# A change to a kernel

A Trainium2 kernel in raw Bass. Each change is traced through the code before it is run; then its result is given, and at the end why.

## The inputs

From the reference program:

~~~python
D_MODEL = 1024
BATCH = 1
SEQ = 256
DEPTH = 2
CHUNK = 64
GDN_HEADS = 8
GDN_DK = 128
GDN_DV = 128
GDN_CONV = 4
GDN_QK = GDN_HEADS * GDN_DK
GDN_V = GDN_HEADS * GDN_DV
GDN_IN = 2 * GDN_QK + 2 * GDN_V + 2 * GDN_HEADS
GDN_DT_MIN = 1e-3
GDN_DT_MAX = 1e-1
S5_GROUP = 16
S5_GROUPS = D_MODEL // S5_GROUP
S5_STATE = 64
S5_DT_MIN = 1e-3
S5_DT_MAX = 1e-1
D_FF = 11 * D_MODEL // 4
N_EXPERTS = 8
TOP_K = 2
D_FF_EXPERT = D_FF // 2
N_EVEN = (DEPTH + 1) // 2
N_ODD = DEPTH // 2
ALPHA = (2 * DEPTH) ** 0.25
BETA_INIT = (8 * DEPTH) ** -0.25
LN_EPS = 1e-5
NORM_EPS = 1e-6
DEPTH_2 = 1
PLE_DIM = 256
CONV_WIDTH = D_MODEL // 2
CONV_HEADS = 8
CONV_K = 3
SGU_WIDTH = D_MODEL // 2
SGU_HEADS = 8
SGU_HEAD_DIM = SGU_WIDTH // SGU_HEADS
CHUNK_2 = 128
MIX_WIDTH = CONV_WIDTH + SGU_WIDTH
IN_PROJ_WIDTH = 3 * CONV_WIDTH + 2 * SGU_WIDTH
N_GROUPS = 4
EXPERTS_PER_GROUP = 8
TOP_K_INNER = 2
D_EXPERT = D_MODEL // 2
EPS = 1e-6
_drawn_inputs = setup_inputs
def setup_inputs(seed=0):
    out = dict(first_inputs(seed))
    for name, value in second_inputs(seed + 1).items():
        if name != "x":
            out[name + "_2"] = value
    return out
def setup_inputs(seed=0):
    import zlib
    import numpy as np
    out = dict(_drawn_inputs(seed))
    spreads = {}
    factors = {'gdn_norm_g': 2.873,
     's5_lam_re': 8.0,
     's5_b_re': 3.083,
     's5_c_re': 3.142,
     'moe_b_router': 8.0,
     'g_sgu_2': 3.185,
     'b_group_2': 6.615,
     'b_router_2': 3.582,
     'g_ple_2': 7.891}
    for name, (base, spread) in spreads.items():
        noise = np.random.default_rng([zlib.crc32(name.encode()), seed]).standard_normal(out[name].shape)
        drawn = base * np.exp(spread * noise) if base else spread * noise
        out[name] = jnp.asarray(drawn.astype(out[name].dtype))
    for name, factor in factors.items():
        out[name] = (out[name] * factor).astype(out[name].dtype)
    return out
~~~

## The kernel

This version passes the check below. Parts that the changes do not touch are left out, as marked.

~~~python
from contextlib import ExitStack
from typing import NamedTuple
import numpy as np
import concourse.bass as bass
from concourse import mybir
F32 = mybir.dt.float32
F32R = mybir.dt.float32r
I32 = mybir.dt.int32
U32 = mybir.dt.uint32
ALU = mybir.AluOpType
ACT = mybir.ActivationFunctionType
AX = mybir.AxisListType
P = 128
SEQ, D = 256, 1024
HALVES, DC = SEQ // P, D // P
# ... lines 16 to 34 left out
UNIT = 4096
RING = 3
# ... lines 37 to 45 left out
        self.sem, self.n = sem, 0
# ... lines 47 to 50 left out
def program(nc, I, out, upto="all"):
    ctx = ExitStack()
    with ctx:
# ... lines 54 to 56 left out
        def sem(name):
            if name not in sems:
                sems[name] = ctx.enter_context(nc.semaphore(name))
            return sems[name]
# ... lines 61 to 71 left out
        psum = ctx.enter_context(nc.psum_tensor("psum", [P, 8, 512], F32))
        bank = [psum[:, i, :] for i in range(8)]
# ... lines 74 to 122 left out
        ring_r = sb("ring_r", [P, RING, UNIT], F32R)
        xT_r = sb("xT_r", [P, DC, SEQ], F32R)
# ... lines 125 to 138 left out
        s5_x_low = hid_low
        mix_high = rounded("mix_high", 0, 3, D)
        x2_low = rounded("x2_low", X2_AT, DC, SEQ)
# ... lines 142 to 145 left out
        SEL_AT = DC * P
# ... lines 147 to 149 left out
        sel_pair = rounded("sel_pair", SEL_AT, HALVES, 2 * P)
# ... lines 151 to 169 left out
        x1_high = xT_r.rearrange("p k t -> p (k t)").rearrange("p (h d) -> p h d", h=HALVES)
        x1_low = s5_in_high[:, 0:HALVES, :]
        x6_high, x6_low = x1_high, lnp_r
# ... lines 173 to 182 left out
        def mm(o, lhsT, rhs, start=True, stop=True, **kw):
            return nc.tensor.matmul(o, lhsT, rhs, start=start, stop=stop, **kw)
        TSTAGE = {0: 0, 1: 1, 2: 2, 4: 3, 5: 4, 6: 5}
        D_S5IN, D_GLU, D_WIN2, D_WOUT2, D_PLE, D_END = 0, 8, 24, 44, 52, 60
        WOUT2_ORDER = ((0, 0), (0, 1), (1, 0), (1, 1), (0, 2), (0, 3), (1, 2), (1, 3))
        def dn_place(p):
            if p < D_GLU:
                return U_S5IN + p // 4, p % 4
            if p < D_WIN2:
                return U_GLU + (p - D_GLU) // 4, p % 4
            if p < D_WOUT2:
                return U_WIN2 + (p - D_WIN2) // 4, p % 4
            if p < D_PLE:
                j, i = WOUT2_ORDER[p - D_WOUT2]
                return U_WOUT2 + j, i
            return U_PLE + 1 + (p - D_PLE) // 4, p % 4
        def dn_columns(p):
            return p < D_GLU or D_WIN2 <= p < D_WIN2 + 12
        def dn_piece(tile, p):
            u, i = dn_place(p)
            if p < D_GLU:
                return tile[:, u % RING, D * i:D * (i + 1)].rearrange("p (k n) -> p k n", k=DC)
            w = tile[:, u % RING, :].rearrange("p (k n) -> p k n", k=DC)
            return w[:, :, i * P:(i + 1) * P] if dn_columns(p) else w[:, 2 * i:2 * i + 2, :]
        def dn_buffer(p):
            t = s5_in_high if p < D_GLU else glu_high if p < D_WIN2 else mix_high if p < D_PLE else ple_high
            return t[:, p % 3, :].rearrange("p (k n) -> p k n", k=DC if dn_columns(p) else 2)
        def dn_high(act, p):
            if p < 3:
                act.wait_ge(sem(f"piece_loaded{p}"), 32)
            else:
                unit_ready(act, dn_place(p)[0])
            if p >= 3:
                act.wait_ge(sem("dense_used"), p - 2)
            act.activation(dn_buffer(p), dn_piece(ring, p), ACT.Copy).then_inc(sem("dense_high"), 1)
        def dn_low(v, p):
            v.wait_ge(sem("dense_high"), p + 1)
            v.tensor_tensor(dn_piece(ring_r, p), dn_piece(ring, p), dn_buffer(p).bitcast(F32), ALU.subtract)\
             .then_inc(sem("dense_low"), 1)
        def dn_columns_tensor(pe, p, o, xh, xlo):
            pe.wait_ge(sem("dense_low"), p + 1)
            wh_, wl_ = dn_buffer(p), dn_piece(ring_r, p)
            for k in range(DC):
                mm(o, wh_[:, k, :], xh[:, k, :], k == 0, False)
# ... lines 227 to 232 stand in the diff
            wh_, wl_ = dn_buffer(p), dn_piece(ring_r, p)
            for h in range(HALVES):
                t = slice(h * P, (h + 1) * P)
                for k in range(2):
                    kk = 2 * i + k
                    mm(o[h], xh[:, kk, t], wh_[:, k, :], kk == 0, False)
                    mm(o[h], xlo[:, kk, t], wh_[:, k, :], False, False)
                    ins = mm(o[h], xh[:, kk, t], wl_[:, k, :], False, kk == DC - 1)
            ins.then_inc(sem("dense_used"), 1)
        def norm_stats(v, n, y, h, j, ins):
            dve_link(v, ins)
            ins = v.bn_stats(stats[:, h, j, :], y[:, h, 512 * j:512 * j + 512])
            if j == 1:
                row_moments(v, n, h, ins)
        def row_sums(v, n, y, h):
            for j in range(2):
                ins = v.bn_stats(stats[:, h, j, :], y[:, h, 512 * j:512 * j + 512])
            row_moments(v, n, h, ins)
        def row_moments(v, n, h, ins):
            dve_link(v, ins)
            dve_link(v, v.bn_aggr(mv[:, h, :], stats[:, h, :, :].rearrange("p a b -> p (a b)")))
            if n >= 4:
                dve_link(v, v.scalar_tensor_tensor(mv[:, h, 1:2], mv[:, h, 0:1], mv[:, h, 0:1], mv[:, h, 1:2], ALU.mult, ALU.add))
            dve_link(v, v.tensor_scalar(rtmp[:, h, :], mv[:, h, 1:2], LN_EPS if n < 4 else NORM_EPS, None, ALU.add))
            v.reciprocal(rtmp[:, h, :], rtmp[:, h, :]).then_inc(sem("var_inv"), 1)
        def rows_at(n):
            return 4 * ROWS_WRITTEN.index(n)
        def norm_half(v, n, y, xn, h):
            if n < 4:
                quarters = (slice(0, 512), slice(512, 1024))
                if h == 0:
                    v.wait_ge(sem("lnp_loaded"), 32 * (n + 1))
                for f in quarters:
                    ins = v.scalar_tensor_tensor(xn[:, h, f], y[:, h, f], mv[:, h, 0:1], lnp[:, 0, f], ALU.subtract, ALU.mult)
                dve_link(v, ins)
                v.wait_ge(sem("rstd_ready"), 2 * n + h + 1)
                for f in quarters:
                    v.scalar_tensor_tensor(xn[:, h, f], xn[:, h, f], rstd[:, h, :], lnp[:, 1, f], ALU.mult, ALU.add)\
                     .then_inc(sem("rows_normed"), 1)
                return
            v.wait_ge(sem("rstd_ready"), 2 * n + h + 1)
            if n < 7:
# ... lines 275 to 298 left out
        def turn_tensor(pe, n, xn):
# ... lines 300 to 303 left out
            pe.wait_ge(sem("xT_ready"), 4 * (t + 1))
            if n in (0, 1):
                if n == 0:
                    awake(8, 4)
                pe.wait_ge(sem("xl_ready"), 4 * (n + 1))
# ... lines 309 to 321 left out
                ins.then_inc(sem("xT_ready"), 1)
# ... lines 323 to 333 left out
        S = cw(HEADS, P)
# ... lines 335 to 383 left out
        def gd_low(v, s):
            v.wait_ge(sem("gdn_high"), 1 + s + 1)
            v.tensor_tensor(gd_piece(ring_r, s), gd_piece(ring, s), gd_buffer(s).bitcast(F32), ALU.subtract)\
# ... lines 387 to 404 left out
        def awake(n, b):
            for _ in range(n):
                mm(bank[b][:, 0:P], ident, ident)
        def gdn_tensor(pe):
            for c in range(QKV):
# ... lines 410 to 412 left out
                wh_, wl_, o = gd_buffer(c), gd_piece(ring_r, c), bank[c % 4][:, 0:SEQ]
# ... lines 414 to 422 left out
            def z_piece(j, i):
                s = QKV + 4 * j + i
                gd_split(pe, s)
                wh_, wl_ = gd_buffer(s), gd_piece(ring_r, s)
# ... lines 427 to 574 left out
            def projected(h, j):
                unit_ready(pe, U_WOUT + j)
                pe.wait_ge(sem("ot_done"), 2 * h + 2)
                w = slot(U_WOUT + j).rearrange("p (k n) -> p k n", k=DC)
                for k in range(DC):
                    ins = mm(bank[4 + 2 * j + h][:, :], oT[:, k, h * P:(h + 1) * P], w[:, k, :], k == 0, k == DC - 1)
                ins.then_inc(sem("wout_ps"), 1)
            turned_out(0)
            projected(0, 0)
            turned_out(1)
            projected(0, 1)
            projected(1, 0)
            turn_half(pe, 0, xres, 0)
            projected(1, 1)
            awake(10, 4)
        def gdn_scalar(act):
# ... lines 591 to 681 left out
            for h in range(HALVES):
                norm_root(act, 0, h)
                turn_half_evacuate(act, 0, None, xT_r, h)
        def gdn_vector(v):
# ... lines 686 to 853 left out
            def x_low(h):
                for q in range(2):
                    o = (slice(None), slice(4 * q, 4 * q + 4), slice(h * P, (h + 1) * P))
                    v.wait_ge(sem("xT_ready"), 2 * h + q + 1)
                    v.tensor_tensor(xl[o], bank3(2 * h + q), xT_r[o].bitcast(F32), ALU.subtract).then_inc(sem("xl_ready"), 1)
# ... lines 859 to 940 left out
        def ffn_tensor(pe):
            for s, (kind, b, c) in enumerate(FF_ORDER[:FF_LAST]):
                pe.wait_ge(sem("ffn_split"), s + 1)
                wh_, wl_ = ff_buffer(s), ff_piece(ring_r, s)
# ... lines 945 to 956 left out
                else:
# ... lines 958 to 960 left out
                    for k in range(DC):
                        mm(o, wh_[:, k, :], xT_r[:, k, :], k == 0, False)
                        mm(o, wl_[:, k, :], xT_r[:, k, :], False, False)
                        ins = mm(o, wh_[:, k, :], xl[:, k, :], False, k == DC - 1)
                ins.then_inc(sem("ffn_used"), 1)
            for h in range(HALVES):
                t = slice(h * P, (h + 1) * P)
                for s in range(FF_LAST, FF_PIECES):
# ... lines 969 to 972 left out
                    wh_, wl_, hh, hl = ff_buffer(s), ff_piece(ring_r, s), ff_hh[:, f % 3, :], ff_hl[:, f % 3, :]
# ... lines 974 to 980 left out
        def ffn_scalar(act):
# ... lines 982 to 1020 left out
            for p in range(3):
                dn_high(act, D_S5IN + p)
            norm_scalar(act, 1)
            turn_evacuate(act, 1, None, xT_r)
# ... lines 1025 to 1030 left out
        def ffn_vector(v):
            for s in range(FF_PIECES + 5):
# ... lines 1033 to 1037 left out
                if s < FF_PIECES:
                    v.wait_ge(sem("ffn_high"), s + 1)
                    v.tensor_tensor(ff_piece(ring_r, s), ff_piece(ring, s), ff_buffer(s).bitcast(F32), ALU.subtract)\
# ... lines 1041 to 1047 left out
            for p in range(2):
                dn_low(v, D_S5IN + p)
# ... lines 1050 to 1056 left out
            for h in range(HALVES):
                for q in range(2):
                    o = (slice(None), slice(4 * q, 4 * q + 4), slice(h * P, (h + 1) * P))
                    v.wait_ge(sem("xT_ready"), 4 + 2 * h + q + 1)
                    v.tensor_tensor(s5_x_low[o], bank3(2 * h + q), xT_r[o].bitcast(F32), ALU.subtract)\
                     .then_inc(sem("xl_ready"), 1)
            dn_low(v, D_S5IN + 2)
# ... lines 1064 to 1218 left out
        def own_step(pe):
            for q in range(DC):
                for part, b in enumerate((bbar_r, bbar_i)):
                    for i in range(PQ):
                        ins = mm(own_all[32 * i:32 * i + 32, q // 4, q % 4, :, :], b[:, PQ * q + i, :],
                                 y_all[:, 0:STEP - 1, part, PQ * q + i, :], part == 0, part == 1, skip_group_check=True)
            ins.then_inc(sem("k0_ps"), 1)
        def s5_tensor(pe):
            def projected(c):
                if c >= 2:
                    pe.wait_ge(sem("s5_u_done"), c - 1)
                dn_columns_tensor(pe, D_S5IN + c, bank[c % 2][:, 0:SEQ], xT_r, s5_x_low)
            def driven(q):
                pe.wait_ge(sem("s5_u_done"), q + 1)
                if q >= 1:
                    pe.wait_ge(sem("s5_pre"), q)
                for ri in range(2):
                    for s in range(STEP):
                        for i in range(PQ):
                            r = slice(32 * i, 32 * i + 32)
                            ins = mm(s5_in()[:, i, ri, :],
                                     bt[r, q, 2 * s + ri, :], uT[r, q, s::STEP], s == 0, s == STEP - 1)
                ins.then_inc(sem("s5_in_ps"), 1)
            def read_out(z):
                if z == 0:
                    pe.wait_ge(sem("k0_done"), PQ * (STEP - 1))
                    pe.wait_ge(sem("s5_pool"), 5)
                if z >= 2:
                    pe.wait_ge(sem("s5_gelu"), 2 * (z - 1))
                yb = bank[6 + z % 2][:, 0:SEQ].rearrange("p (n s) -> p n s", s=STEP)
                u = uT[:, z, :].rearrange("p (n s) -> p n s", s=STEP)
                mm(yb[:, :, STEP - 1], d_diag[:, z, :], u[:, :, STEP - 1], True, False, skip_group_check=True)
                for n in range(STEP - 1):
                    mm(yb[:, :, n:STEP - 1], k_own[n][:, z, :], u[:, :, 0:STEP - 1 - n], False, False, skip_group_check=True)
                pe.wait_ge(sem("s5_post"), z + 1)
                for part, y in enumerate((y_re, y_im)):
                    hh = rotb[z % 2][:, 4 + part, :, :]
                    for i in range(PQ):
                        mm(yb[32 * i:32 * i + 32, :, STEP - 1], y[0][:, PQ * z + i, :], hh[:, i, :], False, part == 1,
                           skip_group_check=True)
                    for n in range(STEP - 1):
                        for i in range(PQ):
# ... lines 1261 to 1267 stand in the diff
                projected(2 * q + 2)
            projected(DC - 1)
            for q in range(3, DC):
                driven(q)
                read_out(q - 3)
            pe.wait_ge(sem("ln_scaled"), 1)
            for m in range(2):
                for k in range(DC):
                    mm(bank[0][:, EXPERTS * m:EXPERTS * (m + 1)], ones, w_ln[:, m, k, :], k == 0, k == DC - 1)
            for z in range(DC - 3, DC):
                read_out(z)
            def turned(h, q):
                pe.wait_ge(sem("glu_summed"), 2 * q + h + 1)
                for c in range(4):
                    ins = pe.transpose(bank[2 * q + h][:, c * P:(c + 1) * P],
                                       xres[:, h, 512 * q + c * P:512 * q + (c + 1) * P], ident)
                ins.then_inc(sem("turned"), 1)
            def logits(h, q):
                pe.wait_ge(sem("xT_ready"), 4 * TSTAGE[2] + 2 * q + h + 1)
                for k in range(4 * q, 4 * q + 4):
                    ins = mm(bank[h][:, 0:EXPERTS], sums_T[:, k, h * P:(h + 1) * P], w_ln[:, 0, k, :], k == 0, k == DC - 1)
                if q == 1:
                    ins.then_inc(sem("logits_ps"), 1)
            def last_rows(h):
                t = slice(h * P, (h + 1) * P)
                for i in range(1, 4):
                    p = D_GLU + 12 + i
                    if h == 0:
                        pe.wait_ge(sem("dense_low"), p + 1)
                    wh_, wl_ = dn_buffer(p), dn_piece(ring_r, p)
                    for k in range(2):
                        kk = 2 * i + k
                        mm(bank[6 + h][:, :], xT_r[:, kk, t], wh_[:, k, :], False, False)
                        mm(bank[6 + h][:, :], hid_low[:, kk, t], wh_[:, k, :], False, False)
                        ins = mm(bank[6 + h][:, :], xT_r[:, kk, t], wl_[:, k, :], False, kk == DC - 1)
                ins.then_inc(sem("dense_used"), 1 + h)
            pe.wait_ge(sem("s5_gelu"), 2 * DC)
            pe.wait_ge(sem("ln_scaled"), 2)
            for j in range(4):
                for i in range(4 if j < 3 else 1):
                    pe.wait_ge(sem("hid_split"), 2 * i + 2)
                    dn_rows_tensor(pe, D_GLU + 4 * j + i, (bank[2 * j][:, :], bank[2 * j + 1][:, :]), xT_r, hid_low)
# ... lines 1310 to 1319 left out
            awake(6, 4)
        def s5_scalar(act):
            act.wait_ge(sem("xl_ready"), 8)
# ... lines 1323 to 1333 left out
            for c in range(DC):
# ... lines 1335 to 1341 left out
                if c + 3 < DC:
                    dn_high(act, D_S5IN + c + 3)
                act.wait_ge(sem("dense_used"), D_S5IN + c + 1)
                act.activation(uT[:, c, :], bank[c % 2][:, 0:SEQ], ACT.Copy).then_inc(sem("s5_u_done"), 1)
            for q in range(DC):
# ... lines 1347 to 1354 left out
                act.activation(xT_r[:, q, :], y, ACT.Gelu).then_inc(sem("s5_gelu"), 1)
# ... lines 1356 to 1359 left out
            def gate(j, h):
                act.wait_ge(sem("dense_used"), D_GLU + (8, 14 + 2 * h)[j])
# ... lines 1362 to 1366 left out
                act.activation(sums_T[:, 4 * q:4 * q + 4, h * P:(h + 1) * P], bank3(2 * q + h), ACT.Copy).then_inc(sem("xT_ready"), 1)
# ... lines 1368 to 1371 left out
            for p in range(D_GLU + 11, D_WIN2):
# ... lines 1373 to 1395 left out
        def s5_vector(v):
# ... lines 1397 to 1430 left out
            dn_low(v, D_S5IN + 3)
# ... lines 1432 to 1435 left out
            for q in range(DC + 2):
                if q < DC:
                    turned_in(q)
                for c in (2 * q + 4, 2 * q + 5):
                    if c < DC:
                        dn_low(v, D_S5IN + c)
# ... lines 1442 to 1493 left out
        def hid_split(v, z):
            v.wait_ge(sem("s5_gelu"), 2 * z + 2)
            v.tensor_tensor(hid_low[:, z, :], s5_hid[:, z, :], xT_r[:, z, :].bitcast(F32), ALU.subtract)\
# ... lines 1497 to 1574 left out
        def m1_pe_names(e):
            even, more = e % 2 == 0, e % 2 == 1 and e < LAST_EXPERT
            if e < 0:
                return ["x0", "x1", "x2", "x3"]
            if e == EXPERTS:
                return ["c0", "c2", "c1", "c3"]
            return (["g0a", "g0b"] + (["c0", "c1", "c2", "c3"] if even and e > 0 else [])
                    + ["u0a", "u0b", "g1a", "g1b", "t0", "u1a", "u1b", "d0a", "d0b", "g2a", "g2b", "t1"]
                    + (["st"] if even else []) + ["u2a", "u2b"] + (["gs"] if even else [])
                    + (["x0", "x1", "x2"] if more else []) + ["d1a", "t2", "d1b"] + (["x3"] if more else []) + ["d2a", "d2b"])
# ... lines 1585 to 1632 left out
        def pair_bank(i, first):
            return bank[(2, 3, 6, 7 if first else 2)[i]]
        def moe1_tensor(pe):
            rank_tensor(pe, 0, mask1, EXPERTS)
            step, actd, dved = sem("m1_pe"), sem("m1_act"), sem("m1_dve")
            def dispatch(i, first=False):
                o = pair_bank(i, first)
                for c in range(2):
                    d = slice((2 * i + c) * P, (2 * i + c + 1) * P)
                    for h in range(HALVES):
                        mm(o[:, 2 * P * c:2 * P * (c + 1)], x1_high[:, h, d], sel_pair[:, h, :], h == 0, False)
                        ins = mm(o[:, 2 * P * c:2 * P * (c + 1)], x1_low[:, h, d], sel_pair[:, h, :], False, h == HALVES - 1)
# ... lines 1645 to 1650 left out
                    for o in range(2):
                        t = selT_pair[:, o, P * (i // 2):P * (i // 2) + P]
                        mm(combine_bank(i), t, OUT_HIGH[o][:, d], o == 0, False)
                        ins = mm(combine_bank(i), t, OUT_LOW[o][:, d], False, o == 1)
                    ins.then_inc(step, 1)
            def three(o, ah, al, home, cols, first, last):
                h, l = wh[home][:, cols], wl[home][:, cols]
                mm(o, ah, h, first, False)
                mm(o, al, h, False, False)
                return mm(o, ah, l, False, last)
            def up(e, name, o):
                n = FF_BLOCKS[int(name[1])] * P
                slots = slice(P * (e % 2), P * (e % 2) + P)
                for ab in range(2):
                    i = 2 * M1_STREAM.index(name) + ab
                    pe.wait_ge(sem("m1_split"), NH * e + i + 1)
                    for k in range(DC // 2):
                        kk = DC // 2 * ab + k
                        ins = three(o[:, 0:n], xeh[:, kk, slots], xel[:, kk, slots], half_home(e, i), slice(n * k, n * k + n),
                                    kk == 0, kk == DC - 1)
                    ins.then_inc(step, 1)
            def turn(e, b, o):
                pe.wait_ge(dved, M1_DVE[e, f"h{b}"])
                for c in range(FF_BLOCKS[b]):
                    ins = pe.transpose(o[:, c * P:(c + 1) * P], e_hid[:, c * P:(c + 1) * P], ident)
                ins.then_inc(step, 1)
            def down(e, b, ab):
                i = 2 * M1_STREAM.index(f"d{b}") + ab
                pe.wait_ge(sem("m1_split"), NH * e + i + 1)
                for c in range(half_size(i) // D):
                    cc = 2 * ab + c
                    for n in range(2):
                        ins = three(bank[4 + n][:, :], hth[:, b % 2, cc, :], htl[:, b % 2, cc, :], half_home(e, i),
                                    slice(D * c + 512 * n, D * c + 512 * n + 512),
                                    b == 0 and cc == 0, b == 2 and cc == FF_BLOCKS[2] - 1)
                ins.then_inc(step, 1)
            def down_last():
                i = 2 * M1_STREAM.index("d2")
                pe.wait_ge(sem("m1_split"), NH * LAST_EXPERT + i + 2)
                for n in range(2):
                    for cc in range(FF_BLOCKS[2]):
                        ins = three(bank[4 + n][:, :], hth[:, 0, cc, :], htl[:, 0, cc, :], half_home(LAST_EXPERT, i + cc // 2),
# ... lines 1693 to 1702 stand in the diff
                if even:
                    pe.wait_ge(dved, M1_DVE[e - 1, "xl3"])
                up(e, "g0", bank[0])
                if e > 0:
                    pe.wait_ge(dved, M1_DVE[e, "ol1"])
                    if even:
                        combine()
                up(e, "u0", bank[1])
                if not even:
                    pe.wait_ge(actd, M1_ACT[e - 1, "gs"])
                up(e, "g1", bank[2])
                if not even:
                    pe.wait_ge(actd, M1_ACT[e - 1, "st"])
                elif e > 0:
                    pe.wait_ge(dved, M1_DVE[e, "c3"])
                turn(e, 0, bank[6])
                up(e, "u1", bank[3])
                pe.wait_ge(dved, M1_DVE[e, "tl0"])
                down(e, 0, 0)
                down(e, 0, 1)
                up(e, "g2", bank[0])
                turn(e, 1, bank[7])
                if even:
                    for o in range(2):
                        for h in range(HALVES):
                            ins = pe.transpose(bank[6][:, SEQ * o + P * h:SEQ * o + P * (h + 1)],
                                               sel_pair[:, h, P * o:P * (o + 1)].bitcast(F32), ident)
                    ins.then_inc(step, 1)
                up(e, "u2", bank[1])
                if even:
                    if e == 0:
                        pe.wait_ge(sem("mask_ready"), 2)
                    for o in range(2):
                        for h in range(HALVES):
                            ins = mm(bank[2][:, o:o + 1], sel_pair[:, h, P * o:P * (o + 1)].bitcast(F32), gate1[:, e + o, h:h + 1],
                                     h == 0, h == HALVES - 1)
                    ins.then_inc(step, 1)
                if more:
                    pe.wait_ge(dved, M1_DVE[e, "s3"])
                    for i in range(3):
                        dispatch(i)
                pe.wait_ge(dved, M1_DVE[e, "tl1"])
# ... lines 1745 to 1756 left out
        def moe1_scalar(act):
            step, ped, dved = sem("m1_act"), sem("m1_pe"), sem("m1_dve")
            def high(e, *halves):
                for i in halves:
                    split_high(act, e, i)
            def gathered(e, i):
                act.wait_ge(ped, M1_PE[e, f"x{i}"])
                act.activation(xeh[:, 2 * i:2 * i + 2, :], pair_bank(i, e < 0).rearrange("p (k t) -> p k t", k=2), ACT.Copy)\
# ... lines 1765 to 1786 left out
            for h in range(HALVES):
                act.wait_ge(sem("rows_normed"), rows_at(2) + 2 * h + 2)
                act.activation(x1_high[:, h, :], xres[:, h, :], ACT.Copy).then_inc(sem("rows_high"), 1)
            top2_scalar(act, 0)
            high(0, 2)
            for i in range(4):
                gathered(-1, i)
            high(0, 3)
            for e in range(EXPERTS):
                even, more = e % 2 == 0, e % 2 == 1 and e < LAST_EXPERT
                if e > 0:
                    outputs(e)
                    high(e, 3)
                high(e, 4, 5)
                silu(e, 0)
                high(e, 6, 7, 8)
                turned(e, 0)
                high(e, 9)
                silu(e, 1)
                high(e, 10, 11, 12, 13, 14)
                turned(e, 1)
                high(e, 15)
# ... lines 1809 to 1812 left out
                high(e, 16, 17)
# ... lines 1814 to 1820 left out
                if e < LAST_EXPERT:
                    high(e + 1, 0, 1)
                    if more:
                        gathered(e, 3)
                    high(e + 1, 2)
# ... lines 1826 to 1836 left out
        def moe1_vector(v):
# ... lines 1838 to 1840 left out
            def low_rows(h):
                v.wait_ge(sem("rows_high"), h + 1)
                v.tensor_tensor(x1_low[:, h, :], xres[:, h, :], x1_high[:, h, :].bitcast(F32), ALU.subtract)\
# ... lines 1844 to 1863 left out
            def selected(pair):
                for o in range(2):
                    for h in range(HALVES):
                        v.tensor_scalar(sel_pair[:, h, P * o:P * (o + 1)], iota, rank1[:, 2 * pair + o, h:h + 1], None, ALU.is_equal)\
                         .then_inc(step, 1)
            def gathered(e, i):
                v.wait_ge(actd, M1_ACT[e, f"xh{i}"])
                v.tensor_tensor(xel[:, 2 * i:2 * i + 2, :], pair_bank(i, e < 0).rearrange("p (k t) -> p k t", k=2),
# ... lines 1872 to 1979 left out
        def m2_pe_names(g):
            even, more = g % 2 == 0, g % 2 == 1 and g < LAST_PACK
            if g < 0:
                return ["x0", "x1", "x2", "x3"]
            if g == PACKS:
                return ["c0", "c2", "c1", "c3"]
            return (["k0", "k1"] + (["c0", "c1", "c2", "c3"] if g > 0 else []) + [f"k{i}" for i in range(2, DC)]
                    + (["st", "gs"] if even else []) + (["x0", "x1", "x2", "x3"] if more else []) + ["t", "d0", "d1", "d2", "d3"])
# ... lines 1988 to 2013 left out
        def moe2_tensor(pe):
# ... lines 2015 to 2018 left out
            def dispatch(i, first=False):
                o = packs_bank(i, first)
                for c in range(2):
                    d = slice((2 * i + c) * P, (2 * i + c + 1) * P)
                    for h in range(HALVES):
                        mm(o[:, 2 * P * c:2 * P * (c + 1)], x6_high[:, h, d], sel_pair[:, h, :], h == 0, False)
                        ins = mm(o[:, 2 * P * c:2 * P * (c + 1)], x6_low[:, h, d], sel_pair[:, h, :], False, h == HALVES - 1)
# ... lines 2026 to 2069 left out
            for g in range(PACKS):
# ... lines 2071 to 2086 left out
                if even:
                    for o in range(2):
                        for h in range(HALVES):
                            ins = pe.transpose(bank[3][:, SEQ * o + P * h:SEQ * o + P * (h + 1)],
                                               sel_pair[:, h, P * o:P * (o + 1)].bitcast(F32), ident)
# ... lines 2092 to 2096 left out
                    for o in range(2):
                        for e in range(PACK):
                            for h in range(HALVES):
                                s0 = P * o + SLOTS2 * e
                                ins = mm(bank[6][SLOTS2 * e:SLOTS2 * (e + 1), o:o + 1], sel_pair[:, h, s0:s0 + SLOTS2].bitcast(F32),
# ... lines 2102 to 2130 left out
        def moe2_scalar(act):
            act.wait_ge(sem("logits_ps"), 2 * HALVES)
            for h in range(HALVES):
                act.wait_ge(sem("rstd_ready"), 2 * 5 + h + 1)
                act.activation(x6_high[:, h, :], xres[:, h, :], ACT.Copy, scale=rstd[:, h, :]).then_inc(sem("rows_high"), 1)
# ... lines 2136 to 2180 left out
        def moe2_vector(v):
# ... lines 2182 to 2205 left out
            for h in range(HALVES):
                v.wait_ge(sem("rows_high"), HALVES + h + 1)
# ... lines 2208 to 2215 left out
            def selected(pair):
                for h in range(HALVES):
                    o = sel_pair[:, h, :].rearrange("p (o e s) -> p o e s", o=2, e=PACK)
# ... lines 2219 to 2265 left out
        OVER_X = ((x1_high.bitcast(F32), x1_low.bitcast(F32)), (x6_high.bitcast(F32), x6_low.bitcast(F32)), (x6_high.bitcast(F32), x6_low.bitcast(F32)))
# ... lines 2267 to 2388 left out
                        y = OVER_SUM[n][:, i // 2, 512 * (i % 2):512 * (i % 2) + 512]
                        ins = v.tensor_tensor(y, y, bank[i][:, :], ALU.add)
                    ins.then_inc(step, 1)
                over_wait(v, n, OVER_EXPERTS[n], 0)
                if n == 1:
                    overflow_vector(v, 2)
        mw = Carver(work, moe_end, WORK)
        NC2 = CW // P
        zT = mw(NC2, SEQ + CONV2_TAPS - 1)
        cT = mw(NC2, SEQ)
        ycT = mw(NC2, SEQ)
        ug = mw(HALVES, CW)
        vg = mw(HALVES, CW)
        wsT = mw(SGU_HEADS, P)
        g_sgu = mw(CW)
        r_diag = mw(HALVES, P)
        r_cols, r_cols2 = mw(SEQ), mw(SEQ)
        vst = mw(HALVES, 6)
        vmv = mw(HALVES, 2)
        vrs = mw(HALVES, 1)
        SD = CW // SGU_HEADS
        w_ple = work[:, X2_AT:X2_AT + 2 * D].rearrange("p (k n) -> p k n", k=2)
        pT = front[:, PT_AT:].rearrange("p (k t) -> p k t", k=2)
        ple_whole = work[:, 0:DC * SEQ].rearrange("p (k t) -> p k t", k=DC)
        x2_whole = work[:, X2_AT:X2_AT + DC * SEQ].rearrange("p (k t) -> p k t", k=DC)
        assert X2_AT + 3 * DC * SEQ <= moe_end and s5_tmp_at == S5_TMP, (moe_end, s5_tmp_at)
        assert mw.at <= EXTRA_AT, mw.at
        ple_g = [ug[:, i, :] for i in range(2)]
        ple_t = vg.rearrange("p a b -> p (a b)")[:, 0:512]
        def x2_round(act, n):
            t = TSTAGE[n]
            for h in range(HALVES):
                for q in range(2):
                    o = (slice(None), slice(4 * q, 4 * q + 4), slice(h * P, (h + 1) * P))
                    act.wait_ge(sem("xT_ready"), 4 * t + 2 * h + q + 1)
                    act.activation(xT_r[o], x2_whole[o], ACT.Copy).then_inc(sem("x_rounded"), 1)
        def x2_split(v, n, *halves):
            m = 0 if n == 4 else 1
            for h in halves or range(HALVES):
                for q in range(2):
                    o = (slice(None), slice(4 * q, 4 * q + 4), slice(h * P, (h + 1) * P))
                    v.wait_ge(sem("x_rounded"), 10 * m + 2 * h + q + 1)
# ... lines 2431 to 2438 stand in the diff
                    pe.wait_ge(sem("mix2_operand"), HALVES)
                    for h in range(HALVES):
                        ins = mm(bank[6][:, h * P:(h + 1) * P], ones, r_diag[:, h, :])
                    ins.then_inc(sem("side_ps"), 1)
            for j in range(2):
                if j == 1:
                    pe.wait_ge(sem("c_done"), NC2)
                o = tuple(bank[6 + h if j == 0 else h][:, :] for h in range(HALVES))
                if j == 0:
                    pe.wait_ge(sem("side_kept"), 2)
                for i in range(4):
                    dn_rows_tensor(pe, D_WIN2 + 12 + 4 * j + i, o, xT_r, x2_low)
            def mixed():
                pe.wait_ge(sem("z2_done"), NC2)
                pe.wait_ge(sem("mix2_operand"), HALVES + 1)
                for h in range(HALVES):
                    pe.wait_ge(sem("v_normed"), h + 1)
                    for e in range(SGU_HEADS):
                        ins = mm(bank[2 + h][:, SD * e:SD * (e + 1)], wsT[:, e, :], vg[:, h, SD * e:SD * (e + 1)])
                    ins.then_inc(sem("mixed_ps"), 1)
            def gates_turned():
                pe.wait_ge(sem("gelu2_done"), 2 * HALVES)
                for h in range(HALVES):
                    pe.wait_ge(sem("ysgu_done"), h + 1)
                    for c in range(NC2):
                        ins = pe.transpose(bank[h][:, c * P:(c + 1) * P], vg[:, h, c * P:(c + 1) * P], ident)
                    ins.then_inc(sem("ys_ps"), 1)
            pe.wait_ge(sem("x_split"), 4 + NC2)
            for p, (j, i) in enumerate(WOUT2_ORDER):
                if p == 2:
                    mixed()
                    pe.wait_ge(sem("gelu2_done"), HALVES)
                if p == 3:
                    gates_turned()
                if p == 4:
                    pe.wait_ge(sem("x_split"), 8 + HALVES)
                if p < 6:
                    dn_rows_tensor(pe, D_WOUT2 + p, (bank[4 + 2 * j][:, :], bank[5 + 2 * j][:, :]), y2_high, y2_low)
            def last_rows(h):
                t = slice(h * P, (h + 1) * P)
                for p in (6, 7):
                    if h == 0:
                        pe.wait_ge(sem("dense_low"), D_WOUT2 + p + 1)
                    wh_, wl_, i = dn_buffer(D_WOUT2 + p), dn_piece(ring_r, D_WOUT2 + p), WOUT2_ORDER[p][1]
# ... lines 2483 to 2487 left out
                ins.then_inc(sem("dense_used"), 1)
# ... lines 2489 to 2496 left out
                pe.wait_ge(sem("xT_ready"), 4 * TSTAGE[5] + 2 * q + h + 1)
# ... lines 2498 to 2516 left out
        def mix2_scalar(act):
            mix2_loads(act)
            for c in range(NC2):
                dn_high(act, D_WIN2 + 3 + c)
                if c == 0:
                    norm_scalar(act, 4)
                act.wait_ge(sem("dense_used"), D_WIN2 + 2 * (c // 2) + 2)
                act.activation(cT[:, c, :], bank[c // 2][:, SEQ * (c % 2):SEQ * (c % 2) + SEQ], ACT.Copy).then_inc(sem("c_done"), 1)
            for p in range(D_WIN2 + 7, D_WIN2 + 17):
                dn_high(act, p)
            for c in range(NC2):
                act.wait_ge(sem("conv2_done"), c + 1)
                act.activation(y2_high[:, c, :], ycT[:, c, :], ACT.Copy).then_inc(sem("x_rounded"), 1)
            dn_high(act, D_WIN2 + 17)
            dn_high(act, D_WIN2 + 18)
            for j in range(2):
                for h in range(HALVES):
                    act.wait_ge(sem("dense_used"), D_WIN2 + 16 + 4 * j)
                    act.activation((ug, vg)[j][:, h, :], bank[6 + h if j == 0 else h][:, :], ACT.Gelu_apprx_tanh,
                                   scale=rstd[:, h, :]).then_inc(sem("gelu2_done"), 1)
                if j == 0:
                    for p in (D_WIN2 + 19, D_WOUT2, D_WOUT2 + 1):
# ... lines 2539 to 2544 left out
            for h in range(HALVES):
                act.wait_ge(sem("ys_ps"), h + 1)
                act.activation(y2_high[:, NC2:, h * P:(h + 1) * P], bank3(h), ACT.Copy).then_inc(sem("x_rounded"), 1)
# ... lines 2548 to 2550 left out
        def mix2_vector(v):
            for h in range(HALVES):
                row_sums(v, 4, xres, h)
            dn_low(v, D_WIN2 + 3)
# ... lines 2555 to 2560 left out
            for p in range(D_WIN2 + 4, D_WIN2 + 8):
# ... lines 2562 to 2566 left out
            for c in range(NC2):
                dn_low(v, D_WIN2 + 8 + c)
# ... lines 2569 to 2571 left out
                v.wait_ge(sem("dense_used"), D_WIN2 + NC2 + 2 * (c // 2) + 2)
                v.tensor_tensor(zT[:, c, CONV2_TAPS - 1:], cT[:, c, :], bank[2 + c // 2][:, SEQ * (c % 2):SEQ * (c % 2) + SEQ],
                                ALU.mult).then_inc(sem("z2_done"), 1)
            v.wait_ge(sem("z2_done"), NC2)
            for c in range(NC2):
                dn_low(v, D_WIN2 + 12 + c)
# ... lines 2578 to 2582 left out
                v.wait_ge(sem("dense_used"), D_WIN2 + 2 * NC2 + 2 * (c // 2) + 2)
                v.tensor_tensor(ycT[:, c, :], ycT[:, c, :], bank[4 + c // 2][:, SEQ * (c % 2):SEQ * (c % 2) + SEQ], ALU.mult)\
                 .then_inc(sem("conv2_done"), 1)
            dn_low(v, D_WIN2 + 16)
            for c in range(NC2):
                v.wait_ge(sem("x_rounded"), 4 + c + 1)
                v.tensor_tensor(y2_low[:, c, :], ycT[:, c, :], y2_high[:, c, :].bitcast(F32), ALU.subtract).then_inc(sem("x_split"), 1)
            for p in (D_WIN2 + 17, D_WIN2 + 18, D_WIN2 + 19, D_WOUT2, D_WOUT2 + 1):
# ... lines 2591 to 2609 left out
            for h in range(HALVES):
                v.wait_ge(sem("x_rounded"), 8 + h + 1)
                v.tensor_tensor(y2_low[:, NC2:, h * P:(h + 1) * P], bank3(h), y2_high[:, NC2:, h * P:(h + 1) * P].bitcast(F32),
# ... lines 2613 to 2615 left out
            def summed(h, j):
                v.wait_ge(sem("dense_used"), D_WOUT2 + 6 + (h + 1) * j)
# ... lines 2618 to 2625 left out
                                bc(g_cols[:, 1, 4 * q:4 * q + 4], 2, P), ALU.mult).then_inc(sem("xT_ready"), 1)
# ... lines 2627 to 2652 left out
        def sums_tensor(pe):
# ... lines 2654 to 2659 left out
            awake(12, 0)
# ... lines 2661 to 2664 left out
                                bc(g_cols[:, 2, 4 * (i % 2):4 * (i % 2) + 4], 2, P), ALU.mult).then_inc(sem("xT_ready"), 1)
        def sums_round(act):
            for m, i in enumerate(QUARTERS):
                act.wait_ge(sem("xT_ready"), 4 * TSTAGE[6] + m + 1)
                act.activation(quarter(xT_r, i), quarter(ple_whole, i), ACT.Copy).then_inc(sem("x_rounded"), 1)
        def sums_split(v):
            for m, i in enumerate(QUARTERS):
                v.wait_ge(sem("x_rounded"), 10 + m + 1)
                v.tensor_tensor(quarter(ple_low, i), quarter(ple_whole, i), quarter(xT_r, i).bitcast(F32), ALU.subtract)\
                 .then_inc(sem("x_split"), 1)
        def ple_tensor(pe):
            pe.wait_ge(sem("x_split"), 14)
            for p in range(5):
                j = p // 4
                dn_rows_tensor(pe, D_PLE + p, (bank[4 + 2 * j][:, :], bank[5 + 2 * j][:, :]), xT_r, ple_low)
            for h in range(HALVES):
                t = slice(h * P, (h + 1) * P)
                for i in range(1, 4):
                    p = D_PLE + 4 + i
                    if h == 0:
                        pe.wait_ge(sem("dense_low"), p + 1)
                    wh_, wl_ = dn_buffer(p), dn_piece(ring_r, p)
                    for k in range(2):
                        kk = 2 * i + k
                        mm(bank[6 + h][:, :], xT_r[:, kk, t], wh_[:, k, :], False, False)
                        mm(bank[6 + h][:, :], ple_low[:, kk, t], wh_[:, k, :], False, False)
                        ins = mm(bank[6 + h][:, :], xT_r[:, kk, t], wl_[:, k, :], False, kk == DC - 1)
                ins.then_inc(sem("dense_used"), 1)
        PLE_MULS = (1, 3, 5, 6)
        def ple_scalar(act):
# ... lines 2695 to 2697 left out
            def gate(i):
                act.wait_ge(sem("dense_used"), D_PLE + (4, 4, 6, 7)[i])
# ... lines 2700 to 2722 left out
        def ple_vector(v):
            v.wait_ge(sem("dense_low"), D_PLE + 2)
# ... lines 2725 to 2754 left out
        def _(sp):
# ... lines 2756 to 2760 left out
            def released(u):
# ... lines 2762 to 2772 left out
                elif u < U_GLU:
                    sp.wait_ge(sem("dense_used"), D_S5IN + 4 * (u - U_S5IN + 1))
                elif u < U_MOE1:
                    sp.wait_ge(sem("dense_used"), D_GLU + 4 * (u - U_GLU + 1))
                elif u < U_WIN2:
                    sp.wait_ge(sem("m1_split"), 2 * (u - U_MOE1 + 1))
                elif u < U_WOUT2:
                    sp.wait_ge(sem("dense_used"), D_WIN2 + 4 * (u - U_WIN2 + 1))
                elif u < U_MOE2:
                    sp.wait_ge(sem("dense_used"), D_WOUT2 + 6 + 2 * (u - U_WOUT2))
# ... lines 2783 to 2855 left out
            if LAST >= 6:
                sp.wait_ge(sem("dense_used"), D_WOUT2)
# ... lines 2858 to 2861 left out
                sp.wait_ge(sem("x_split"), 8 + HALVES)
                for n in (4, 5):
                    pack_load(n)
                for n in (7, 8):
                    released(M2_RING[n])
                    pack_load(n)
                sp.wait_ge(sem("rank_ps"), 2)
                pack_load(LAST_HOME, slice(0, PT_AT))
                sp.wait_ge(sem("side_kept"), 2 + 4)
                pack_load(LAST_HOME, slice(PT_AT, UNIT))
                for n in range(HOMES2, UNITS2):
                    unit_read(n - HOMES2)
                    pack_load(n)
                overflow_sync(sp, 1)
            if LAST >= 7:
                for u in (U_PLE + 1, U_PLE + 2):
                    home = [i for i in M2_RING if M2_RING[i] % RING == u % RING][0]
                    unit_read(max(n for n in range(UNITS2) if n % HOMES2 == home))
                    dense(u, U_PLE)
            nst = {1: 0, 2: 1, 3: 2, 4: 4, 5: 5, 6: 6, 7: 7}[LAST]
            src = xn if LAST == 7 else xres
            if LAST == 7:
                for h in range(HALVES):
                    sp.wait_ge(sem("ple_sig"), 5 + h)
                    sp.dma_start(out[h, :, 0:512], xn[:, h, 0:512]).then_inc(sem("stored"), 16)
                for h in range(HALVES):
                    sp.wait_ge(sem("rows_normed"), rows_at(7) + h + 1)
                    sp.dma_start(out[h, :, 512:], xn[:, h, 512:]).then_inc(sem("stored"), 16)
            for h in range(HALVES if LAST < 7 else 0):
                sp.wait_ge(sem("rows_normed"), rows_at(nst) + 2 * h + 2)
                sp.dma_start(out[h], src[:, h, :]).then_inc(sem("stored"), 16)
            sp.wait_ge(sem("stored"), 16 * STORES)
        @block.tensor
        def _(pe):
            gdn_tensor(pe)
            turn_tensor(pe, 0, xres)
            phase_end(pe, 1)
            if LAST >= 2:
                ffn_tensor(pe)
                own_step(pe)
                awake(16, 4)
                turn_half(pe, 1, xres, 0)
# ... lines 2904 to 2910 stand in the diff
                moe1_tensor(pe)
                overflow_tensor(pe, 0)
                awake(24, 0)
# ... lines 2914 to 2920 stand in the diff
            if LAST >= 6:
                moe2_tensor(pe)
                sums_tensor(pe)
            if LAST >= 7:
                ple_tensor(pe)
        @block.scalar
        def _(act):
            gdn_scalar(act)
            phase_end(act, 1)
            if LAST >= 2:
                ffn_scalar(act)
            if LAST >= 3:
                s5_scalar(act)
            if LAST >= 4:
                moe1_scalar(act)
                overflow_scalar(act, 0)
                for p in range(D_WIN2, D_WIN2 + 3):
                    dn_high(act, p)
                norm_scalar(act, 3)
                x2_round(act, 4)
                phase_end(act, 4)
            if LAST >= 5:
                mix2_scalar(act)
            if LAST >= 6:
                moe2_scalar(act)
                overflow_scalar(act, 1)
                for p in range(D_PLE, D_PLE + 2):
                    dn_high(act, p)
                sums_round(act)
                dn_high(act, D_PLE + 2)
            if LAST >= 7:
                ple_scalar(act)
        @block.vector
        def _(v):
            gdn_vector(v)
            phase_end(v, 1)
            if LAST >= 2:
                ffn_vector(v)
            if LAST >= 3:
                s5_vector(v)
            if LAST >= 4:
                flag = moe1_vector(v)
# ... lines 2963 to 2979 left out
        def _(g):
# ... lines 2981 to 2984 left out
            if LAST >= 4:
                for p in range(D_WIN2, D_WIN2 + 3):
# ... lines 2987 to 2999 left out
    I = {name: nc.dram_tensor(name, a.shape, F32, kind="ExternalInput").ap() for name, a in arrays.items()}
# ... lines 3001 to 3106 left out
~~~

## The check

Each version is built for the chip and then run in the instruction-level simulator with its race detector on. The run must end, and the outputs must be finite and agree with the reference within bounds. A version can fail by a data race, a semaphore race, a deadlock, NaN or inf, wrong values, a read of memory that it has not written, or a refusal by the build. The simulator fills memory that was never written with NaN and refuses most reads of bytes that still belong to an earlier tile.

## Change 1, to the kernel above

~~~diff
--- before.py
+++ after.py
@@ -227,6 +227,15 @@
                 mm(o, wl_[:, k, :], xh[:, k, :], False, False)
                 ins = mm(o, wh_[:, k, :], xlo[:, k, :], False, k == DC - 1)
             ins.then_inc(sem("dense_used"), 1)
+        def dn_columns_high(pe, p, o, xh):
+            pe.wait_ge(sem("dense_low"), p + 1)
+            for k in range(DC):
+                mm(o, dn_buffer(p)[:, k, :], xh[:, k, :], k == 0, False, skip_group_check=True)
+                mm(o, dn_piece(ring_r, p)[:, k, :], xh[:, k, :], False, False, skip_group_check=True)
+        def dn_columns_rest(pe, p, o, xlo):
+            for k in range(DC):
+                ins = mm(o, dn_buffer(p)[:, k, :], xlo[:, k, :], False, k == DC - 1, skip_group_check=True)
+            ins.then_inc(sem("dense_used"), 1)
         def dn_rows_tensor(pe, p, o, xh, xlo):
             pe.wait_ge(sem("dense_low"), p + 1)
             i = dn_place(p)[1]
@@ -1261,7 +1270,10 @@
                             ins = mm(yb[32 * i:32 * i + 32, 1:, n], y[n + 1][:, PQ * z + i, :], hh[:, i, 0:NSTEP - 1], False, part == 1,
                                      skip_group_check=True)
                 ins.then_inc(sem("s5_y_ps"), 1)
-            projected(0)
+            pe.wait_ge(sem("xl_ready"), 4 + 1)
+            dn_columns_high(pe, D_S5IN, bank[0][:, 0:SEQ], xT_r)
+            pe.wait_ge(sem("xl_ready"), 8)
+            dn_columns_rest(pe, D_S5IN, bank[0][:, 0:SEQ], s5_x_low)
             for q in range(3):
                 projected(2 * q + 1)
                 driven(q)
@@ -1693,10 +1705,22 @@
                                     slice(D * (cc % 2) + 512 * n, D * (cc % 2) + 512 * n + 512),
                                     False, cc == FF_BLOCKS[2] - 1)
                     ins.then_inc(step, 1)
-            awake(16, 4)
+            def dispatch_part(i, x1, high):
+                for c in range(2):
+                    d = slice((2 * i + c) * P, (2 * i + c + 1) * P)
+                    for h in range(HALVES):
+                        ins = mm(pair_bank(i, True)[:, 2 * P * c:2 * P * (c + 1)], x1[:, h, d], sel_pair[:, h, :],
+                                 high and c == 0 and h == 0, not high and c == 1 and h == HALVES - 1, skip_group_check=True)
+                return ins
+            awake(20, 4)
             pe.wait_ge(dved, M1_DVE[-1, "s3"])
+            pe.wait_ge(sem("rows_high"), HALVES)
+            for i in range(2):
+                dispatch_part(i, x1_high, True)
             pe.wait_ge(sem("rows_split"), HALVES)
-            for i in range(4):
+            for i in range(2):
+                dispatch_part(i, x1_low, False).then_inc(step, 1)
+            for i in range(2, 4):
                 dispatch(i, True)
             for e in range(EXPERTS):
                 even, more = e % 2 == 0, e % 2 == 1 and e < LAST_EXPERT
@@ -2431,8 +2455,9 @@
                     v.tensor_tensor(x2_low[o], x2_whole[o], xT_r[o].bitcast(F32), ALU.subtract).then_inc(sem("x_split"), 1)
         def mix2_tensor(pe):
             pe.wait_ge(sem("x_split"), 4)
+            dn_columns_rest(pe, D_WIN2, bank[0][:, 0:SEQ], x2_low)
             for j in range(3):
-                for c in range(NC2):
+                for c in range(1 if j == 0 else 0, NC2):
                     dn_columns_tensor(pe, D_WIN2 + NC2 * j + c, bank[2 * j + c // 2][:, SEQ * (c % 2):SEQ * (c % 2) + SEQ],
                                       xT_r, x2_low)
                 if j == 0:
@@ -2904,7 +2929,6 @@
                 awake(6, 4)
                 turn_half(pe, 1, xres, 1)
                 pe.wait_ge(sem("xT_ready"), 4 * (TSTAGE[1] + 1))
-                pe.wait_ge(sem("xl_ready"), 8)
             if LAST >= 3:
                 s5_tensor(pe)
             if LAST >= 4:
@@ -2914,7 +2938,9 @@
                 turn_half(pe, 4, xres, 0)
                 turn_half(pe, 4, xres, 1)
                 pe.wait_ge(sem("xT_ready"), 4 * (TSTAGE[4] + 1) - 2)
-                awake(10, 0)
+                awake(6, 0)
+                pe.wait_ge(sem("x_rounded"), 4)
+                dn_columns_high(pe, D_WIN2, bank[0][:, 0:SEQ], xT_r)
                 phase_end(pe, 4)
             if LAST >= 5:
                 mix2_tensor(pe)
~~~

### Trace

**Step 1. The diff, hunk by hunk.**
- Hunk A adds `dn_columns_high` (waits `dense_low`, issues high·high and low·high products, no increment) and `dn_columns_rest` (high·low products, increments `dense_used`).
- Hunk B replaces `projected(0)` with a wait `xl_ready` >= 5, the high part into `bank[0][:, 0:256]`, a wait `xl_ready` >= 8, then the rest.
- Hunk C adds `dispatch_part`, raises `awake(16, 4)` to `awake(20, 4)`, and splits dispatches 0 and 1 (banks 2 and 3) into parts gated by `rows_high` >= 2 and `rows_split` >= 2. Dispatches 2 and 3 (banks 6 and 7) are unchanged.
- Hunk D makes `mix2_tensor` start with the rest of piece `D_WIN2` = 24, and the j == 0 loop starts at c = 1.
- Hunk E drops `xl_ready` >= 8 from the tensor block.
- Hunk F turns `awake(10, 0)` into `awake(6, 0)`, then a wait `x_rounded` >= 4 and the high part of piece 24 into bank 0, before `phase_end(pe, 4)`.

**Step 2. Arithmetic of the split columns.** `dn_columns_tensor` issues three products for each k. The split issues 16 matmuls, then 8. Only k == 0 of the first line has start True. By the Trainium skill's PSUM page that clears the bank's bits over the written quadrants, then sets those of columns 0:256. The other 23 add. The last, at k = 7, carries stop and `dense_used`. The sum is the same set of terms in another order.

**Step 3. Hunk B, bank 0.** Who still reads bank 0 when `xl_ready` reaches 5? The vector loop reads `bank3(2 * h + q)` and increments per quarter. The first trip is h = 0, q = 0: bank 0, raising the count from 4 to 5. Trips 2 to 4 read banks 1, 2 and 3 for 6, 7 and 8. The scalar copies into `xT_r` are covered by the retained `pe.wait_ge(sem("xT_ready"), 4 * (TSTAGE[1] + 1))`, that is 8. All of `xT_r` is therefore written and bank 0 is free. DVE reading banks 1 to 3 beside PE writing bank 0 is no collision.

**Step 4. Hunk B, weights and the removed wait.** `dense_low` >= 1 comes from `for p in range(2): dn_low(v, D_S5IN + p)`, printed ahead of the subtraction loop; `dense_high` 1 comes from the three `dn_high` calls ahead of `norm_scalar(act, 1)`. Neither needs a PE step after the new wait. Does `s5_x_low` get read early? No: the rest follows `xl_ready` >= 8. `projected(1)` writes bank 1 after that same wait, so the removed wait's cover of banks 1 to 3 survives. `dense_used` still becomes 1 once per piece, which lets `dn_high` of piece 3 go.

**Step 5. Hunk C, bits.** For i = 0 the high part issues c=0,h=0 (start), c=0,h=1, c=1,h=0, c=1,h=1. The start clears bank 2 for all four quadrants, since the output has 128 partitions. At c=1,h=0 the bits of columns 256:512 are clear, so the product overwrites; h=1 adds. Then i = 1 does the same in bank 3. The low parts add four products to each bank with no start. Would a start at c = 1 have wiped c = 0 between the parts? `high and c == 0 and h == 0` excludes it. Columns 0:256 never see stop True; the skill says `last_mm` has no observable effect. The existing `read_out` also leaves columns with n < STEP-1 of block 0 without a stop, because its last matmuls cover `1:` only, under the same `skip_group_check=True`.

**Step 6. Hunk C, data and order.** `x1_high` is written by ACT with two `rows_high` increments, matched by the wait for 2. `sel_pair` is covered by `M1_DVE[-1, "s3"]`. `x1_low` is read after `rows_split` >= 2. Both views are [128, 2, 1024] F32R, and d = (2i+c)·128 reaches 512 for i <= 1. Banks 2 and 3 previously held `turned(h, 1)` transposes; ACT copies them out with `xT_ready`, and `logits(h, 1)` waits for counts 11 and 12 on PE before this point. The bank of `rank_tensor` is left out, but its ranks feed the `selected` writes behind "s3", a wait that still stands first. Reads of DVE between "s3" and `rows_split` are not all printed; the printed one, `low_rows`, touches SBUF only.

**Step 7. Hunk C, counts.** `M1_PE` for e = -1 is x0, x1, x2, x3. The increments come from low part 0, low part 1, dispatch 2, dispatch 3, in that order, one each. ACT `gathered(-1, 0)` thus reads bank 2 only after its last product. Matmuls complete in program order, so the increment on the last one covers the high part too. The four extra `awake` matmuls join sixteen already at the same place in bank 4 and cross no new wait.

**Step 8. Hunk F, operands and bank 0.** `x_rounded` >= 4 is met by `x2_round(act, 4)`, whose four copies wait `xT_ready` 13 to 16. So `x2_whole` is complete, the PSUM quarters are evacuated, and all of `xT_r` is rewritten. The later users of `x_rounded` follow in ACT order. `x2_split` on DVE reads `x2_whole` and `xT_r` in SBUF, so PE reading `xT_r` beside it is read against read. `awake(6, 0)` stays behind `xT_ready` >= 14. Is anything put in bank 0 between the parts? `phase_end(pe, 4)`, whose body is left out, and `wait x_split 4` stand between; no printed matmul does.

**Step 9. Hunk F, possible cycle.** PE now waits `dense_low` >= 25 before `phase_end`. ACT issues `dn_high` for 24 to 26 before `norm_scalar(act, 3)`; piece 26 needs `dense_used` 24, reached at the end of the GLU pieces. The low halves of 24 to 26 precede `mix2_vector`, which begins with piece 27; a `range(D_WIN2, D_WIN2 + 3)` loop stands in the `g` block with its body left out. The same count was needed by the first mix2 matmul, and no printed line makes those halves depend on PE progress past this point. Piece 27's `dn_high` waits `dense_used` 25, which the rest supplies after `x_split` >= 4.

**Step 10. Hunk D.** Piece 24 is done by high plus rest, and c = 1 starts piece 25 in `bank[0][:, 256:512]`. Its start clears bank 0's bits after piece 24's last add, so data stays. `dense_used` runs 25, 26 and on, as `act.wait_ge(sem("dense_used"), D_WIN2 + 2 * (c // 2) + 2)` expects. For j = 1 and 2 the range starts at 0, so no piece is lost or doubled.

**Step 11. Weighing.** No fault follows from the printed lines. The riskiest new access is the early write into bank 0 at `xl_ready` >= 5, closed by the vector loop reading bank 0 on its first trip. Next is the early wait on `dense_low` 25, whose producer is partly unseen. The forecast is a pass.

Verdict before the run: it passes the check (chance of passing: 90 in 100).

### Result

The version passed the check. It also gave the right result on a Trainium2 chip.

## Why change 1 passed

A near version failed with a data race:

~~~text
PsumBankConflict: PSUM bank conflict (core 0): PE WRITE(psum) and the earlier DVE READ(psum) both use PSUM bank 0, partitions 0-31, and nothing orders them: the earlier instruction is DVE instruction #636 and engine PE is only synchronized with DVE instructions through #635.
Prior Instruction I-13680 : DVE TensorTensor wait:S[xT_ready]>=5 out=[dt.float32r@sb_hid_low_set:[[2048, 128], [256, 4], [1, 128]]] in=[dt.float32@psum_set:[[4096, 128], [1, 512]], dt.float32@sb_xT_r_set:[[2048, 128], [256, 4], [1, 128]]] op=AluOpType.subtract  update:S[xl_ready]++1
[cut]
~~~

From that version to this one:

~~~diff
--- before.py
+++ after.py
@@ -1271,4 +1271,5 @@
                                      skip_group_check=True)
                 ins.then_inc(sem("s5_y_ps"), 1)
+            pe.wait_ge(sem("xl_ready"), 4 + 1)
             dn_columns_high(pe, D_S5IN, bank[0][:, 0:SEQ], xT_r)
             pe.wait_ge(sem("xl_ready"), 8)
@@ -1710,5 +1711,5 @@
                     for h in range(HALVES):
                         ins = mm(pair_bank(i, True)[:, 2 * P * c:2 * P * (c + 1)], x1[:, h, d], sel_pair[:, h, :],
-                                 high and h == 0, not high and h == HALVES - 1, skip_group_check=True)
+                                 high and c == 0 and h == 0, not high and c == 1 and h == HALVES - 1, skip_group_check=True)
                 return ins
             awake(20, 4)
~~~

The easiest place to break was bank 0 at the start of `s5_tensor`. The change removes the block's `pe.wait_ge(sem("xl_ready"), 8)` and moves the high products of piece 0 ahead of the remaining wait for 8. DVE still reads `bank3(2 * h + q)` for `s5_x_low`, and its first trip, h = 0 and q = 0, reads bank 0. In this version `pe.wait_ge(sem("xl_ready"), 4 + 1)` stands before `dn_columns_high(pe, D_S5IN, bank[0][:, 0:SEQ], xT_r)`. The fifth `xl_ready` increment is the one attached to that read. The other three reads use banks 1 to 3, and the wait for 8 precedes `projected(1)`, which writes bank 1.

The near version lacks only this wait at this place. Its other difference, in `dispatch_part`, is a separate fault that the message does not report: a start at c = 1 would clear the bits of columns 0:256, and the low part would then overwrite their high sum. Its message names a DVE TensorTensor with `wait:S[xT_ready]>=5` and `update:S[xl_ready]++1`, reading PSUM bank 0, against a PE write of bank 0. That is the first trip, since 4 + 0 + 0 + 1 = 5. The wait `xT_ready` >= 8 did not order it, because DVE reads after ACT's copies and signals through `xl_ready`. In the kernel before the change the removed wait for 8 protected the pair.

The rule is the PSUM page's: two engines must not use one bank and quadrant together. The message shows the checker enforcing it.

The trace in hindsight. The forecast was right. Step 3 decided it: trip h = 0, q = 0 reads bank 0 and raises `xl_ready` from 4 to 5, which the message's instruction confirms. Recounted: 24 matmuls in the split, `logits(h, 1)` waits 11 and 12, `x2_round` waits 13 to 16, `dense_low` 25. Step 9 rested on left-out lines for the low halves of pieces 24 to 26, step 8 on the unseen body of `phase_end`, step 6 on the unseen bank of `rank_tensor`, and step 3 on the unseen ACT copies. The simulator pass settles that these cause no deadlock or reported race there. The right result on the chip also agrees with the accumulation order of steps 2 and 5.

To carry over. When matmuls are moved ahead of a wait that the change removes or splits, find every engine still reading the target PSUM bank and keep a wait that covers that read, such as one on the increment attached to it; a wait for another engine's copy of the same bank does not cover a read that comes after that copy.
